# A change to a kernel

A Trainium2 kernel in raw Bass. Each change is traced through the code before it is run; then its result is given, and at the end why.

## The inputs

From the reference program:

~~~python
D_MODEL = 1024
BATCH = 1
SEQ = 1024
DEPTH = 2
DEC_BATCH = 8
DEC_SEQ = 8
PAST_LEN = 8192
PAGE_SIZE = 128
N_EVEN = (DEPTH + 1) // 2
N_ODD = DEPTH // 2
HEAD_DIM = 64
SB_HEADS = 8
SB_WIDTH = SB_HEADS * HEAD_DIM
SB_BLOCK = 128
SSM_WIDTH = D_MODEL // 2
SSM_GROUP = 16
SSM_GROUPS = SSM_WIDTH // SSM_GROUP
SSM_STATE = 64
DIL_PATTERNS = ((128, 1), (512, 4), (2048, 16))
DIL_HEADS = 4
DIL_WIDTH = DIL_HEADS * HEAD_DIM
DIL_BLOCK = 128
ML_HEADS = 4
ML_HEAD_DIM = 128
ML_WIDTH = ML_HEADS * ML_HEAD_DIM
ML_CHUNK = 64
D_FF = 4 * D_MODEL
ROPE_THETA = 10000.0
LN_EPS = 1e-5
DN_ALPHA = (2 * DEPTH) ** 0.25
DN_BETA = (8 * DEPTH) ** -0.25
EVEN_IN = 3 * SB_WIDTH + SSM_WIDTH
EVEN_OUT = SB_WIDTH + SSM_WIDTH
ODD_IN = 3 * len(DIL_PATTERNS) * DIL_WIDTH + 4 * ML_WIDTH + 2 * ML_HEADS
ODD_OUT = DIL_WIDTH + ML_WIDTH
kernel_name = "hybrid_sb_s5_dilated_mlstm_step"
~~~

The reference program's inputs, by name, type and shape:

~~~text
x_prompt: float32 [1, 1024, 1024]
x_sample: float32 [8, 8, 1024]
cache_sb_kv: float32 [1, 640, 128, 2, 8, 64]
state_ssm: float32 [1, 8, 2, 32, 64]
cache_dil0_kv: float32 [1, 8, 128, 2, 4, 64]
cache_dil1_kv: float32 [1, 8, 512, 2, 4, 64]
cache_dil2_kv: float32 [1, 8, 2048, 2, 4, 64]
state_mlstm_c: float32 [1, 8, 4, 128, 128]
state_mlstm_n: float32 [1, 8, 4, 128]
state_mlstm_m: float32 [1, 8, 4]
page_table: int32 [8, 64]
w_in_even: float32 [1, 1024, 2048]
w_out_even: float32 [1, 1024, 1024]
sb_bias: float32 [1, 8]
ssm_lambda_re: float32 [1, 32, 64]
ssm_lambda_im: float32 [1, 32, 64]
ssm_log_dt: float32 [1, 32]
ssm_b_re: float32 [1, 32, 64, 16]
ssm_b_im: float32 [1, 32, 64, 16]
ssm_c_re: float32 [1, 32, 16, 64]
ssm_c_im: float32 [1, 32, 16, 64]
ssm_d: float32 [1, 32, 16]
ssm_w_glu: float32 [1, 512, 512]
w_in_odd: float32 [1, 1024, 4360]
w_out_odd: float32 [1, 768, 1024]
mlstm_b_if: float32 [1, 2, 4]
ln_mix_g: float32 [2, 1024]
ln_mix_b: float32 [2, 1024]
ln_ffn_g: float32 [2, 1024]
ln_ffn_b: float32 [2, 1024]
ffn_w1: float32 [2, 1024, 4096]
ffn_w2: float32 [2, 4096, 1024]
~~~

## The kernel

This version passes the check below. Parts that the changes do not touch are left out, as marked.

~~~python
from contextlib import ExitStack
import numpy as np
import concourse.bass as bass
import concourse.mybir as mybir
F32 = mybir.dt.float32
I32 = mybir.dt.int32
F32R = mybir.dt.float32r
ALU = mybir.AluOpType
ACT = mybir.ActivationFunctionType
AX = mybir.AxisListType
P = 128
SEQ = 1024
DB, DS = 8, 8
# ... lines 14 to 93 left out
def turn_and_project(K, T, xH, xL, qT_at, uT_at, I, space):
    nc, io = K.nc, K.io
    w_in = io["w_in_even"][0].rearrange("(k p) n -> p k n", p=P)
    RING, PIECES, NB = 4, 4, 6
    PK = KD // PIECES
    with ExitStack() as ctx:
# ... lines 100 to 108 left out
        banks = [ctx.enter_context(nc.psum_tensor(f"pe_b{i}", [P, 512], F32)) for i in range(NB)]
# ... lines 110 to 152 left out
        def copy(eng, which, run, split_tile, split_weights):
# ... lines 154 to 157 left out
            for i, u in enumerate(units):
# ... lines 159 to 166 left out
                if kind == "T" and SLABS[s][1] is T["uT"]:
                    run(by_chunk(T["uT"], 2 * SLABS[s][2] + f)[:, :, n0 // DS:(n0 + nn) // DS],
                        banks[i % NB][:, 0:nn].rearrange("p (k t) -> p t k", t=DS))
                elif kind == "T":
                    run(SLABS[s][1][:, 2 * SLABS[s][2] + f, n0:n0 + nn], banks[i % NB][:, 0:nn])
                elif kind == "v":
                    col = HALF * SLABS[s][2]
                    run(T["v"][0:rows_of(f), f, col:col + HALF], banks[i % NB][0:rows_of(f), 0:HALF])
                else:
                    if f >= 2:
                        eng.wait_ge(kn_stored[f % 2], 16 * (f // 2))
                    run(kn[0:rows_of(f), f % 2, :], banks[i % NB][0:rows_of(f), :])
        with nc.Block() as block:
# ... lines 180 to 243 left out
            def _(pe):
# ... lines 245 to 254 left out
                for i, u in enumerate(units):
# ... lines 256 to 262 left out
                    if i >= NB:
                        pe.wait_ge(copied[i % 2], (i - NB) // 2 + 1)
                    if kind == "kn":
# ... lines 266 to 269 left out
                        for c in range(4):
                            mm = pe.transpose(banks[i % NB][0:r, c * P:(c + 1) * P], T["kT"][:, c, f * P:f * P + r], K.ident[:, :])
                    else:
                        for k in range(KD):
# ... lines 274 to 278 left out
                            for n, (p, q) in enumerate(((0, 0), (0, 1), (1, 0))):
                                mm = pe.matmul(banks[i % NB][:, 0:nn], a[p], b[q], start=(k == 0 and n == 0), stop=(k == KD - 1 and n == 2))
                    mm.then_inc(done, 1)
STEPS = NPAGES // 2
# ... lines 283 to 287 left out
NSTEP = DB // 2 * STEPS
# ... lines 289 to 327 left out
                sp.dma_start(half, self.cache[bass.ds(page, 1), :, :, :]).then_inc(self.kv_loaded[g % SLOTS][b], 16)
PIECE = 3
AHEAD = 2
def prompt_blocks():
    blocks = []
    for c in range(SBH // 2):
        for qb in (7, 0, 6, 1, 5, 2, 4, 3):
            n = qb + 1
            parts = (n + PIECE - 1) // PIECE
            hi = n
            for i in range(parts):
                lo = hi - (hi + parts - i - 1) // (parts - i)
                blocks.append((c, qb, lo, hi))
                hi = lo
    return blocks
def stick_both(K, T, I, factors):
    nc, io = K.nc, K.io
    blocks = prompt_blocks()
    NB, NU, CH = len(blocks), 2 * len(blocks), PIECE * P
    with ExitStack() as ctx:
        sb = lambda name, shape, dt=F32: ctx.enter_context(nc.sbuf_tensor("ss_" + name, shape, dt))
        more = sb("kv", [P, LOOSE, 4, 2 * HW])
        I.kv = [K.x[:, 0:4, :], K.x[:, 4:8, :]] + [more[:, i] for i in range(LOOSE)]
        kv, kv_loaded, bias, mask, hmask, sel = I.kv, I.kv_loaded, I.bias, I.mask, I.hmask, I.sel
        kT = sb("kT", [P, 4, 2, 2, PAIRS, 2])
        z, l, left = sb("z", [P, 2 * PAGE]), sb("l", [P, 2 * PAGE + 1]), sb("left", [P, 2, 2 * PAGE + 1])
        w, wT = sb("w", [P, 2, PAIRS, 2]), sb("wT", [P, 2 * PAGE])
        qbd = sb("qbd", [P, DB, 4, QUAD])
        hidden, seen = sb("hidden", [P, CH]), sb("seen", [P, CH])
        pbias, pless = sb("pbias", [P, SBH]), sb("pless", [P, SBH])
        less, none, carry0 = sb("less", [P, 1]), sb("none", [P, 1]), sb("carry0", [P, 4])
        zn, ln_ = sb("zn", [P, 4, NSMP]), sb("ln", [P, 4, NSMP])
        newacc, om = sb("newacc", [P, 4, P]), sb("om", [P, 2, P])
        pair = om[:, 0, :]
        pwT, pl, pz = sb("pwT", [P, 4, CH]), sb("pl", [P, 3, CH + 1]), sb("pz", [P, 2, CH])
        wnT = pwT[0:NSMP, 2:4, :].rearrange("p a b -> p (a b)")[:, 0:4 * P].rearrange("p (a b) -> p a b", a=4)
        turn_b = [ctx.enter_context(nc.psum_tensor(f"ss_tk{i}", [P, 4, P], F32)) for i in range(3)]
        zw = ctx.enter_context(nc.psum_tensor("ss_zw", [P, 512], F32))
        zb, wb = zw[:, 0:2 * PAGE], zw[:, 2 * PAGE:4 * PAGE]
        ob = ctx.enter_context(nc.psum_tensor("ss_ob", [P, 512], F32))
        zp = [ctx.enter_context(nc.psum_tensor(f"ss_zp{hh}", [P, 512], F32)) for hh in range(2)]
        to = ctx.enter_context(nc.psum_tensor("ss_to", [P, 512], F32))
        op = to[:, CH:CH + P]
        S = {n: K.sem("ss_" + n) for n in (
            "set", "qbd", "zn", "dve", "wn", "wnt", "wntc", "pvn", "newacc", "k_turned", "logits",
            "share", "kept", "summed", "weights", "w_turned", "wT_ready", "pv_done", "om", "sel", "out", "znc", "nkept", "nsh")}
        k_copied = [K.sem("ss_kca"), K.sem("ss_kcv")]
        p_loaded, p_logits, p_left, p_read, p_summed, p_carried, p_weights, p_turned, p_out, p_kept, p_set, p_seen, p_masks = (
            K.sem("sp_" + n) for n in ("ld", "lg", "left", "read", "sum", "car", "w", "trn", "out", "kept", "set", "seen", "masks"))
        p_copied = [K.sem("sp_tca"), K.sem("sp_tcv")]
        moved = [K.sem("sp_mva"), K.sem("sp_mvv")]
        QBD = 1 + 4
        END = STEPS - 1
        width = lambda u: P * (blocks[u // 2][3] - blocks[u // 2][2])
        first = lambda k: blocks[k][3] == blocks[k][1] + 1
        tick = lambda g: g + AHEAD
        copier = lambda u: int(first(u // 2))
        copies = lambda which, u: sum(copier(n) == which for n in range(u + 1))
        with nc.Block() as block:
            @block.sync
            def _(sp):
                sp.dma_start(pbias[:, :], io["sb_bias"][0].partition_broadcast(P)).then_inc(p_loaded, 16)
                sp.dma_start(hidden[:, CH - P:CH], io["c_strict"]).then_inc(p_loaded, 16)
                for g in range(NSTEP):
                    if g >= SLOTS:
                        sp.wait_ge(S["pv_done"], g - SLOTS + 1)
                    I.pages(sp, g)
            @block.tensor
            def _(pe):
                def turn_keys(g, j):
                    m = 4 * g + j
                    if m >= 3:
                        pe.wait_ge(k_copied[(m - 3) % 2], (m - 3) // 2 + 1)
                    if j % 2 == 0:
                        pe.wait_ge(kv_loaded[g % SLOTS][j // 2], 32 * (g // SLOTS + 1))
                    for c in range(4):
                        mm = pe.transpose(turn_b[m % 3][:, c, :], kv[g % SLOTS][:, j, c * P:(c + 1) * P], K.ident[:, :])
                    mm.then_inc(S["k_turned"], 1)
                def scores(g):
                    for which in range(2):
# ... lines 408 to 413 stand in the diff
                        for c in range(4):
                            lo = QUAD * c
                            mm = pe.matmul(zb[lo:lo + QUAD, :], qbd[:, 2 * (g // STEPS) + b, c, :],
                                           kT[:, c, b, :, :, :], start=(b == 0), stop=(b == 1))
                    mm.then_inc(S["logits"], 1)
                def turn_weights(g):
                    pe.wait_ge(S["weights"], g + 1)
                    for r in range(2):
                        mm = pe.transpose(wb[:, r * P:(r + 1) * P], w[:, r, :, :].rearrange("p q a -> p (q a)"), K.ident[:, :])
                    mm.then_inc(S["w_turned"], 1)
                def values(g):
                    s = g % STEPS
                    pe.wait_ge(S["wT_ready"], g + 1)
                    if s == 0 and g == 0:
                        pe.wait_ge(S["newacc"], 1)
                    elif s == 0:
                        pe.wait_ge(S["om"], g // STEPS)
                    for r in range(2):
                        for b in range(2):
                            for c in range(4):
                                lo = QUAD * c
                                mm = pe.matmul(ob[lo:lo + QUAD, b * P:(b + 1) * P], wT[:, r * P + lo:r * P + lo + QUAD],
                                               kv[g % SLOTS][:, 2 * b + r, HW + c * P:HW + (c + 1) * P],
                                               start=(s == 0 and r == 0 and b == 0), stop=(s == END and r == 1 and b == 1),
                                               skip_group_check=True)
                    mm.then_inc(S["pv_done"], 1)
                def gather(i):
                    pe.wait_ge(S["om"], i + 1)
                    flat = sel[:, :, :].rearrange("p a b -> p (a b)")
                    for n, part in enumerate((om[:, 0, :], om[:, 1, :], newacc[:, i, :])):
                        mm = pe.matmul(wb[:, 0:8 * DS], part, flat, start=(n == 0), stop=(n == 2))
                    mm.then_inc(S["sel"], 1)
                def prompt_scores(k):
                    c, qb, b0, b1 = blocks[k]
                    n = (b1 - b0) * P
                    if k >= 1:
                        pe.wait_ge(p_read, 2 * k)
                    for hh in range(2):
                        lo = HD * hh
                        mm = pe.matmul(zp[hh][:, 0:n], K.xT[lo:lo + HD, c, qb * P:(qb + 1) * P],
                                       T["kT"][lo:lo + HD, c, b0 * P:b1 * P], start=True, stop=True)
                    mm.then_inc(p_logits, 1)
                def prompt_turn(u):
                    k = u // 2
                    pe.wait_ge(p_weights, u + 1)
                    if u == 0:
                        pe.wait_ge(p_masks, 1)
                    if u >= 1:
                        pe.wait_ge(p_copied[copier(u - 1)], copies(copier(u - 1), u - 1))
                    if k >= 2:
                        pe.wait_ge(p_kept, k - 1)
                    for n in range(0, width(u), P):
                        mm = pe.transpose(to[:, n:n + P], pz[:, u % 2, n:n + P], K.ident[:, :])
                    mm.then_inc(p_turned, 1)
                def prompt_values(k):
                    c, qb, b0, b1 = blocks[k]
                    for which in range(2):
                        pe.wait_ge(p_copied[which], copies(which, min(2 * k + 3, NU - 1)))
                    if k >= 1:
                        pe.wait_ge(p_kept, k)
                    for i in range(b1 - b0):
                        for hh in range(2):
                            lo, h = HD * hh, 2 * c + hh
                            mm = pe.matmul(op[lo:lo + HD, :], T["v"][:, b0 + i, h * HD:(h + 1) * HD],
                                           pwT[:, (2 * k + hh) % 4, i * P:(i + 1) * P], start=(i == 0), stop=(i == b1 - b0 - 1))
                    mm.then_inc(p_out, 1)
                def turn_new():
                    pe.wait_ge(S["wn"], 1)
                    for bp in range(4):
                        mm = pe.transpose(ob[0:NSMP, bp * P:(bp + 1) * P], zn[:, bp, :], K.ident[:, :])
                    mm.then_inc(S["wnt"], 1)
                def values_new():
                    pe.wait_ge(S["wntc"], 1)
                    for bp in range(4):
                        for c in range(4):
                            lo = QUAD * c
                            mm = pe.matmul(ob[lo:lo + QUAD, bp * P:(bp + 1) * P], wnT[:, bp, lo:lo + QUAD],
                                           T["v"][0:NSMP, TT - 1, c * P:(c + 1) * P], start=True, stop=True)
                    mm.then_inc(S["pvn"], 1)
                pe.wait_ge(moved[1], 1)
                prompt_scores(0)
                pe.wait_ge(S["qbd"], QBD)
                for bp in range(4):
                    for b in range(2):
                        for c in range(4):
                            lo = QUAD * c
                            mm = pe.matmul(zb[lo:lo + QUAD, bp * NSMP:(bp + 1) * NSMP], qbd[:, 2 * bp + b, c, :],
                                           T["kT"][:, c, SEQ:NT], start=(b == 0), stop=(b == 1))
                mm.then_inc(S["zn"], 1)
                pe.wait_ge(p_loaded, 32)
                pe.transpose(to[:, 0:P], hidden[:, CH - P:CH], K.ident[:, :]).then_inc(p_seen, 1)
                pe.wait_ge(moved[0], 2)
                pe.wait_ge(moved[1], 2)
                for g in range(NSTEP + 1):
                    t = tick(g)
                    if g < NSTEP:
                        turn_keys(g, 0)
                        turn_keys(g, 1)
                    if t - 2 < NU:
                        prompt_turn(t - 2)
                    if g < NSTEP:
                        turn_keys(g, 2)
                        turn_keys(g, 3)
                    if g >= 1:
                        turn_weights(g - 1)
                    if t % 2 == 0 and t // 2 < NB:
                        prompt_scores(t // 2)
                    if t % 2 == 1 and 0 <= (t - 5) // 2 < NB:
# ... lines 522 to 532 stand in the diff
                gather(DB // 2 - 1)
            @block.vector
            def _(v):
                step = Chain(v, S["dve"])
                flat = lambda t: t.rearrange("p a b -> p (a b)")
                def copy_keys(g, j):
                    v.wait_ge(S["k_turned"], 4 * g + j + 1)
                    if g >= 1:
                        v.wait_ge(S["logits"], g)
                    v.tensor_copy(kT[:, :, j // 2, :, :, j % 2],
                                  turn_b[(4 * g + j) % 3][:, :, :].rearrange("p c (q a) -> p c a q", a=2)).then_inc(k_copied[1], 1)
                def left_before(g):
                    v.wait_ge(S["kept"], g + 1)
                    before = left[:, (g - 1) % 2, 0:1] if g % STEPS else carry0[:, g // STEPS:g // STEPS + 1]
                    v.tensor_tensor_scan(left[:, g % 2, ::-1], l[:, ::-1], none[:, 0:1].to_broadcast([P, 2 * PAGE + 1]),
                                         before, ALU.mult, ALU.add).then_inc(S["summed"], 1)
                    v.wait_ge(S["summed"], g + 1)
                def weigh(g):
                    v.wait_ge(S["share"], g + 1)
                    if g >= 1:
                        v.wait_ge(S["w_turned"], g)
                    v.tensor_tensor(w[:, :, :, :], z[:, :].rearrange("p (a q r) -> p r q a", a=2, r=2),
                                    left[:, g % 2, 1:2 * PAGE + 1].rearrange("p (a q r) -> p r q a", a=2, r=2), ALU.mult).then_inc(S["weights"], 1)
                def take_outputs(i):
                    v.wait_ge(S["pv_done"], STEPS * (i + 1))
                    if i >= 1:
                        v.wait_ge(S["sel"], i)
                    v.tensor_tensor(om[:, :, :], ob[:, 0:2 * P].rearrange("p (a b) -> p a b", a=2), hmask[:, :, :], ALU.mult).then_inc(S["om"], 1)
                def keep_outputs(i):
                    v.wait_ge(S["sel"], i + 1)
                    v.tensor_copy(K.xT[:, 0:4, SEQ + i * (2 * DS):SEQ + (i + 1) * (2 * DS)],
                                  wb[:, 0:8 * DS].rearrange("p (a b) -> p a b", a=4)).then_inc(S["out"], 1)
                def prompt_left(u):
                    n, i = width(u), u % 3
                    v.wait_ge(p_left, u + 1)
                    own = pl[:, i, CH - n:CH][:, ::-1]
                    if first(u // 2):
                        v.tensor_tensor_scan(own, own, hidden[:, CH - n:CH][:, ::-1], 1.0, ALU.mult, ALU.max).then_inc(p_summed, 1)
                    else:
                        v.wait_ge(p_carried, u - 1)
                        v.tensor_tensor_scan(own, own, none[:, 0:1].to_broadcast([P, n]), pl[:, i, CH:CH + 1],
                                             ALU.mult, ALU.add).then_inc(p_summed, 1)
                def prompt_copy(u):
                    k, n = u // 2, width(u)
                    v.wait_ge(p_turned, u + 1)
                    if k >= 2:
                        v.wait_ge(p_out, k - 1)
                    v.tensor_tensor(pwT[:, u % 4, 0:n], to[:, 0:n], seen[:, CH - n:CH], ALU.mult).then_inc(p_copied[1], 1)
                def prompt_keep(k):
                    c, qb, b0, b1 = blocks[k]
                    home = K.xT[:, c, qb * P:(qb + 1) * P]
                    v.wait_ge(p_out, k + 1)
                    if first(k):
                        v.tensor_copy(home, op).then_inc(p_kept, 1)
                    else:
                        v.wait_ge(p_kept, k)
                        v.tensor_tensor(home, home, op, ALU.add).then_inc(p_kept, 1)
                v.tensor_copy(K.xT[:, 0, :], T["qT"][:, 0, :]).then_inc(moved[1], 1)
                v.wait_ge(S["qbd"], 1)
                for hh in range(2):
                    lo = HD * hh
                    for b in range(2):
                        at = 2 * DS * b + DS * hh
                        v.tensor_copy(qbd[lo:lo + HD, b::2, :, at:at + DS],
                                      T["qT"][lo:lo + HD, :, SEQ:NT].rearrange("p c (b s) -> p b c s", b=DB)[:, b::2, :, :]).then_inc(S["qbd"], 1)
                v.memset(none[:, :], 0.0).then_inc(S["set"], 1)
                v.memset(l[:, 2 * PAGE:2 * PAGE + 1], 1.0).then_inc(S["set"], 1)
                v.wait_ge(p_loaded, 32)
                v.tensor_scalar(pless[:, :], pbias[:, :], -1.0, None, ALU.mult).then_inc(p_set, 1)
                v.wait_ge(I.loaded, 16 * I.LOADS)
                v.tensor_scalar(less[:, :], bias[:, :], -1.0, None, ALU.mult).then_inc(S["set"], 1)
                v.tensor_copy(K.xT[:, 2, :], T["qT"][:, 2, :]).then_inc(moved[1], 1)
                v.memset(hidden[:, 0:CH - P], 0.0).then_inc(p_set, 1)
                v.memset(seen[:, 0:CH - P], 1.0).then_inc(p_set, 1)
                v.wait_ge(moved[0], 2)
                v.wait_ge(moved[1], 2)
                v.memset(pl[:, :, CH:CH + 1], 1.0).then_inc(p_set, 1)
                v.wait_ge(S["zn"], 1)
                v.tensor_tensor(flat(zn[:, :, :]), zb, flat(mask[:, 1]), ALU.add).then_inc(S["znc"], 1)
                step(v.tensor_tensor(pair, hmask[:, 0, :], hmask[:, 1, :], ALU.add))
# ... lines 613 to 628 left out
                for g in range(NSTEP + 1):
# ... lines 630 to 637 left out
                    if g > STEPS and g < NSTEP and g % STEPS == 1:
# ... lines 639 to 642 left out
                    if g < NSTEP:
# ... lines 644 to 646 left out
                    if g < NSTEP:
# ... lines 648 to 651 left out
                    if g > STEPS and g < NSTEP and g % STEPS == 1:
# ... lines 653 to 657 left out
                    if t % 2 == 1 and 0 <= (t - 5) // 2 < NB:
# ... lines 659 to 663 left out
            def _(p):
# ... lines 665 to 676 left out
                for g in range(NSTEP + 1):
# ... lines 678 to 683 left out
            def _(a):
# ... lines 685 to 699 left out
                def copy_weights(g):
# ... lines 701 to 703 left out
                    a.activation(wT[:, :], wb, ACT.Copy).then_inc(S["wT_ready"], 1)
# ... lines 705 to 737 left out
                for g in range(NSTEP + 1):
# ... lines 739 to 744 left out
                    if g < NSTEP:
# ... lines 746 to 748 left out
                    if g < NSTEP:
# ... lines 750 to 793 left out
        self.K, self.I = K, I
# ... lines 795 to 945 left out
        S = {n: K.sem("s5_" + n) for n in ("h0ld", "cld", "padz", "kz", "caz", "own", "wr", "wi",
                                           "cturn", "cS", "hturn", "h0", "wturn", "bT", "kd", "KT", "xd", "xc", "cat", "ca",
                                           "tapped", "rin", "pin", "scan", "pback", "Hset", "Hn", "yd", "yc", "lastr", "fin", "fturn", "osem", "sto")}
# ... lines 949 to 1274 left out
def project_and_norm(K, tag, weights, kt, residual, gain, bias, high_part, low, ahead, given=None, high_w=None):
    nc, io = K.nc, K.io
    LAG = 2
    with ExitStack() as ctx:
# ... lines 1279 to 1291 left out
        with nc.Block() as block:
# ... lines 1293 to 1309 left out
            def _(pe):
# ... lines 1311 to 1342 left out
                def early(u):
# ... lines 1344 to 1346 left out
                    unit_of_up(pe, out_b[(u + 2) % 4], u, ahead.high, ahead.low, high_part, low).then_inc(ahead.early, 1)
                for t in range(TT + LAG):
# ... lines 1349 to 1352 left out
                    if t == TT - 1:
                        pe.wait_ge(ahead.low_set, 1)
                        early(0)
                        early(1)
                    if t == TT:
                        early(2)
                early(3)
# ... lines 1360 to 1475 left out
def feed_forward(K, tag, layer, xH, xL, first_w1, gain, bias, rows, ahead=None):
# ... lines 1477 to 1482 left out
    with ExitStack() as ctx:
# ... lines 1484 to 1527 left out
        with nc.Block() as block:
# ... lines 1529 to 1645 left out
            def _(a):
# ... lines 1647 to 1657 left out
                def body(i, c):
# ... lines 1659 to 1662 left out
                    for u in range(UP + 1):
                        if u < UP:
                            nn = THIRDS[u // KF][1]
                            if first(i, c) and u < EARLY_UNITS:
                                a.wait_ge(first_w1.early, u + 1)
# ... lines 1668 to 1972 left out
def dilated_both(K, G, g, weights, ahead):
# ... lines 1974 to 1980 left out
    before = [tile_tokens(g - 1, t).start >= tile_step(g - 1) for t in range(NTL)]
    with ExitStack() as ctx:
# ... lines 1983 to 2019 left out
        with nc.Block() as block:
# ... lines 2021 to 2037 left out
            def _(pe):
# ... lines 2039 to 2068 left out
                def scores(u):
                    lo_k = low_key(u)
                    if u >= 1:
                        pe.wait_ge(z_ready, u)
                    for h in range(DILH):
                        lo = HD * (h % 2)
                        mm = pe.matmul(z_b[:, slot(h), lo_k:], pqkT[lo:lo + HD, h // 2, u * P:(u + 1) * P],
                                       pqkT[lo:lo + HD, 2 + h // 2, (u - 1) * P + lo_k:(u + 1) * P], start=True, stop=True)
                    mm.then_inc(logits, 1)
# ... lines 2078 to 2100 left out
                for t in range(TT + 1):
                    if t < NTL:
                        scores(t)
# ... lines 2104 to 2253 left out
def last_prompt_and_rows(K, G, weights, next_weights, first_keys):
# ... lines 2255 to 2262 left out
    with ExitStack() as ctx:
# ... lines 2264 to 2280 left out
        gs, before, end_m, ends, one, m_out, wo = (row(n, [MH, NSMP]) for n in ("gs", "bf", "em", "ends", "one", "mo", "wo"))
# ... lines 2282 to 2289 left out
        with nc.Block() as block:
# ... lines 2291 to 2310 left out
            def _(pe):
                def scores(u):
                    lo_k = low_key(u)
                    if u >= 1:
                        pe.wait_ge(z_ready, u)
                    for h in range(DILH):
                        lo = HD * (h % 2)
                        mm = pe.matmul(z_b[:, slot(h), lo_k:], qkT[lo:lo + HD, h // 2, u * P:(u + 1) * P],
                                       qkT[lo:lo + HD, 2 + h // 2, (u - 1) * P + lo_k:(u + 1) * P], start=True, stop=True)
                    mm.then_inc(logits, 1)
# ... lines 2321 to 2367 left out
                for t in range(NTL + 3):
                    if t < NTL:
                        scores(t)
# ... lines 2371 to 2638 left out
def mlstm_project(K, G, first_slab):
# ... lines 2640 to 2659 left out
    early = min(i for i, u in enumerate(units) if u[1] == "kn")
    keys_done = max(i for i, u in enumerate(units) if u[1] == "k") + 1
    NB = 4
# ... lines 2663 to 2671 left out
    with ExitStack() as ctx:
# ... lines 2673 to 2675 left out
        banks = [ctx.enter_context(nc.psum_tensor(f"mp_b{i}", [P, 512], F32)) for i in range(NB)]
# ... lines 2677 to 2717 left out
        with nc.Block() as block:
# ... lines 2719 to 2762 left out
            def _(pe):
                def unit(i):
# ... lines 2765 to 2767 left out
                    if i >= NB:
                        pe.wait_ge(copied, i - NB + 1)
                    b = banks[i % NB]
# ... lines 2771 to 2787 left out
                def scores(g):
                    qk = G["qks"][g]
                    if g >= 1:
                        pe.wait_ge(lse_out, g)
                        pe.wait_ge(masked, g)
                        pe.wait_ge(probs, g)
                    for h in range(DILH):
                        lo = HD * (h % 2)
                        pe.matmul(n_b[h % 2][:, h // 2, :], qk[lo:lo + HD, h // 2, :], qk[lo:lo + HD, 2 + h // 2, :], start=True, stop=True)
                    pe.wait_ge(red, DB * (g + 1))
                    for h in range(DILH):
                        mm = pe.transpose(c_b[:, slot(h), :], s_[:, g % 2, :, :, h].rearrange("p b i -> p (b i)"), K.ident[:, :])
                    mm.then_inc(raw, 1)
# ... lines 2801 to 2840 left out
                for i in range(len(units)):
# ... lines 2842 to 2844 left out
                    if i in scores_at:
                        scores(scores_at.index(i))
# ... lines 2847 to 2854 left out
            def _(a):
                load_exp_and_ln(nc)
                def copy(i):
                    s, kind, f, n = units[i]
                    b, r = banks[i % NB], rows_of(f) if n is None else P
# ... lines 2860 to 2929 left out
                for i in range(len(units)):
                    if i == early:
# ... lines 2932 to 3005 left out
def mlstm_states(K, G, ahead):
# ... lines 3007 to 3009 left out
    NU = len(units)
    W, L, RING = MD + 1, TT - 1, 4
    STEPS = NU + 5
# ... lines 3013 to 3017 left out
    with ExitStack() as ctx:
# ... lines 3019 to 3033 left out
        bank = lambda name, shape: ctx.enter_context(nc.psum_tensor(name, shape, F32))
# ... lines 3035 to 3050 left out
        with nc.Block() as block:
# ... lines 3052 to 3092 left out
            def _(pe):
                def scores(u):
                    c, h = units[u]
                    t = slice(c * P, (c + 1) * P)
                    if u >= 1:
                        pe.wait_ge(pr, u)
                    pe.matmul(s_b[:, 0, :], mkT[:, h, t], mqT[:, h, t], start=True, stop=True).then_inc(sc, 1)
# ... lines 3100 to 3168 left out
                for s in range(STEPS):
                    if s < NU:
                        scores(s)
# ... lines 3172 to 3496 left out
class FirstChunk(Ahead):
    def __init__(self, K, layer):
# ... lines 3499 to 3503 left out
        self.high_set, self.low_set, self.early = K.sem(f"w1h_{layer}"), K.sem(f"w1l_{layer}"), K.sem(f"w1e_{layer}")
# ... lines 3505 to 3599 left out
~~~

## The check

Each version is built for the chip and then run in the instruction-level simulator with its race detector on. The run must end, and the outputs must be finite and agree with the reference within bounds. A version can fail by a data race, a semaphore race, a deadlock, NaN or inf, wrong values, a read of memory that it has not written, or a refusal by the build. The simulator fills memory that was never written with NaN and refuses most reads of bytes that still belong to an earlier tile. The race detector takes semaphore waits and drains, with what follows from them, as order. Queue order serves between TensorE's matmuls and transposes, except in the row-tile case below; on another engine it does not order a compute instruction's write after an earlier compute instruction's read, whatever the distance. It also counts as data races, when nothing orders them, two engines on one PSUM bank and 32-partition quadrant, reads included; two matmuls from different row tiles of one tiling mode into one bank and quadrant; and two Pool instructions in which different Q7 cores both read or both write the same 16 partitions, the cores being counted from each operand's start partition. A wait on an engine's compute instruction covers its earlier compute instructions. Most reads of SBUF or PSUM bytes last written under another tensor's name are refused, padding included.

## Change 1, to the kernel above

~~~diff
--- before.py
+++ after.py
@@ -408,6 +408,8 @@
                         pe.wait_ge(k_copied[which], 2 * g + 2)
                     if g == 0:
                         pe.wait_ge(S["znc"], 1)
+                    else:
+                        pe.wait_ge(S["wT_ready"], g)
                     if g >= STEPS and g % STEPS == 1:
                         pe.wait_ge(S["out"], g // STEPS)
                     for b in range(2):
@@ -522,11 +524,14 @@
                         prompt_values((t - 5) // 2)
                     if g == 0:
                         turn_new()
+                    early = t % 2 == 0 and t // 2 < NB and g < NSTEP
+                    if early:
+                        scores(g)
                     if g >= 1:
                         values(g - 1)
                     if g > STEPS and g < NSTEP and g % STEPS == 1:
                         gather(g // STEPS - 1)
-                    if g < NSTEP:
+                    if g < NSTEP and not early:
                         scores(g)
                     if g == 0:
                         values_new()
~~~

### Trace

1. Hunk 1: in `scores(g)`, for g ≥ 1, adds `pe.wait_ge(S["wT_ready"], g)`. It touches the semaphore `wT_ready`, the bank `ss_zw` (`zb`, `wb`) and `wT`.
Hunk 2: on trips with even `t`, `t // 2 < NB` and `g < NSTEP`, `scores(g)` is issued before `values(g - 1)` and `gather`. It touches `zb`, `qbd`, `kT` and the semaphores `logits`, `k_copied`, `znc`, `out`.

2. Which trips are early? `t = g + 2`, so `t` is even when g is even. In `prompt_blocks`, n = 8, 1, 7, 2, 6, 3, 5, 4 gives parts 3, 1, 3, 1, 2, 1, 2, 2, which is 15 for each c. With 8 heads NB = 60. The definitions of `SBH` and `NPAGES` are left out; 8192/128 = 64 pages would give STEPS = 32 and NSTEP = 128. Early trips are then g = 0, 2, ..., 116. From g = 118, `t // 2` = 60 and the old place is used. At g = NSTEP neither branch runs. `early` and `not early` exclude each other, so each `scores(g)` is issued once and `logits` still reaches g+1 after it.

3. Trip g = 0: the old order was `turn_new`, `scores(0)`, `values_new`, since `values` and `gather` are skipped. The new order is identical.

4. What did `values(g - 1)` give to `scores(g)`? `zw` is [P, 512] fp32, 2048 bytes, one bank. `wb` is sliced at `r * P` for two r and `wT` is `2 * PAGE` wide, so `zb` is columns 0:256 and `wb` 256:512. ScalarE reads it in `a.activation(wT[:, :], wb, ACT.Copy).then_inc(S["wT_ready"], 1)`. The Trainium skill, "PSUM — Partial Sum Buffer", states that two engines on one bank and quadrant collide even on disjoint columns. `values(g - 1)` waits `wT_ready >= (g - 1) + 1 = g`. The new wait in `scores(g)` has the same value: g = 2 waits 2, g = 64 waits 64, g = 116 waits 116. The increment sits on the reading instruction itself, so the copy of `wb` has finished before the matmuls write `zb`. On late trips the wait repeats one already passed.

5. Are the readers of `zb` from step g-1 finished? `turn_weights(g - 1)` stays ahead of the early call and waits `weights >= g`. `weigh(g - 1)` increments it after `v.wait_ge(S["share"], g)` and, through `left_before`, after `kept`. The ScalarE lines that increment `share` and `kept` are left out. The chain in front of `scores(g)` is untouched by the move.

6. The other wait in `values`: `elif s == 0: pe.wait_ge(S["om"], g // STEPS)`. For `values(g - 1)` this needs (g - 1) % 32 == 0, so g = 33, 65, 97, all odd. At g = 1 the `newacc` wait applies, also odd. Early trips are even, so no early `scores` skips these waits.

7. Does an early `scores` overtake `gather`? `gather` writes `wb[:, 0:64]` in the same bank at `g % STEPS == 1`, and `scores(g)` then waits `out >= g // STEPS` for `keep_outputs`. With STEPS even these trips are odd, and the order gather, then scores, is kept. Were STEPS odd, g = STEPS + 1 would be even and `scores` would wait for an `out` that needs the later `gather`. That case rests on the left-out `NPAGES`; 64 pages exclude it.

8. Can the earlier position block? Early `scores(g)` waits `k_copied[which] >= 2g + 2` and `wT_ready >= g`. The second was already the next wait on TensorE at that place. The first needs the key copies of step g. `copy_keys(g, j)` waits `k_turned >= 4g + j + 1`, given earlier in the trip, and `logits >= g`, given in trip g-1. The danger is a VectorE or ScalarE wait on `pv_done >= g` placed before those copies. The printed waiters are the sync queue (`g - SLOTS + 1` before `I.pages(sp, g)`) and `take_outputs(i)`, at `STEPS * (i + 1)`: 32, 64, 96 and 128. `pv_done` = 32 comes from `values(31)` in trip 32, which is early. If VectorE called `take_outputs(0)` before its key copies of step 32, a cycle would form. The VectorE loop shows two branches on `g > STEPS and g % STEPS == 1`, trips 33, 65, 97; their bodies are left out, as are the waits of `copy_weights`. `copy_weights(g)` needs `turn_weights(g)` of trip g+1, which follows `values(g - 1)` on the queue. No printed line closes a cycle.

9. Accumulation and data. `scores` uses `start=(b == 0)` in bank `ss_zw`; `values` accumulates in `ss_ob`, a different bank, so swapping them clears no bits of the open group. `scores` reads `qbd` and `kT`, `values` reads `wT` and `kv`; neither writes what the other reads. The Trainium skill, "TensorE: Matmul & The Clock Gate", states that matmuls start and end in program order. All contract over 128 partitions, so no row-tile pair arises.

10. New neighbours. After an early `scores(g)`, ScalarE may read `zb` while TensorE runs `values(g - 1)` into `ss_ob`: separate banks. The preceding `prompt_scores` writes `zp[0]`, `zp[1]`. The next TensorE write to `ss_zw` is `turn_weights(g)`, behind `weights >= g + 1`.

11. Forecast. No fault was followed to a failure. The riskiest new access is the early write of `zb` beside ScalarE's read of `wb` in one bank, closed by `pe.wait_ge(S["wT_ready"], g)`. A deadlock at trips 32, 64 or 96 through unprinted queue order remains possible but is not shown. The version is expected to pass.

Verdict before the run: it passes the check (chance of passing: 85 in 100).

### Result

The version passed the check. It also gave the right result on a Trainium2 chip.

## Why change 1 passed

A near version failed with a data race:

~~~text
PsumBankConflict: PSUM bank conflict (core 0): PE WRITE(ss_zw) and the earlier Activation READ(ss_zw) both use PSUM bank 3, partitions 0-31, and nothing orders them: the earlier instruction is Activation instruction #106 and engine PE is only synchronized with Activation instructions through #105.
Prior Instruction I-20566 : ACT Activation wait:S[ss_pv_done]>=1 out=[dt.float32@ss_wT_set:[[256, 128], [1, 256]]] in=[dt.float32@ss_zw_set+256:[[512, 128], [1, 256]], 0, 1, 0] func=ActivationFunctionType.Copy  update:S[ss_wT_ready]++1
[cut]
~~~

From that version to this one:

~~~diff
--- before.py
+++ after.py
@@ -409,4 +409,6 @@
                     if g == 0:
                         pe.wait_ge(S["znc"], 1)
+                    else:
+                        pe.wait_ge(S["wT_ready"], g)
                     if g >= STEPS and g % STEPS == 1:
                         pe.wait_ge(S["out"], g // STEPS)
~~~

`zb` and `wb` are columns 0:256 and 256:512 of `ss_zw`, a [P, 512] fp32 tensor of 2048 bytes per partition, one bank. ScalarE reads `wb` in `a.activation(wT[:, :], wb, ACT.Copy).then_inc(S["wT_ready"], 1)`. In the old order `values(g - 1)` ran first, and its `pe.wait_ge(S["wT_ready"], g + 1)`, of value g for that call, also held back `scores(g)`. An early `scores(g)` stands ahead of that wait, so it needs its own: `pe.wait_ge(S["wT_ready"], g)`.

The near version lacks that line. Its message names the copy, I-20566, reading `ss_zw` at offset 256 and incrementing `ss_wT_ready`, against a PE write in bank 3, partitions 0-31. The PE instruction is cut; it is likely the `c = 0` matmul of `scores(2)`. The copy's wait `ss_pv_done >= 1` fits `copy_weights(1)`, the copy issued for the first early trip after g = 0.

The rule comes from the Trainium skill, "PSUM — Partial Sum Buffer", and the message agrees: two engines on one bank and quadrant collide even on disjoint columns, so a semaphore must order them. The near version on a chip: not run.

The trace in hindsight. The forecast was right. Step 4 decided it: one bank, ScalarE's read of `wb`, and the new wait equal to the one in `values(g - 1)`. Step 4 inferred the left-out `PAGE`, and the message bears it out with a read of 256 columns at offset 256. Steps 2, 6 and 7 rested on left-out `SBH` and `NPAGES`; NB = 60 and STEPS = 32 were inferred, and the run does not print them. Steps 5 and 8 rested on left-out ScalarE and VectorE lines. The run ended, which settles the deadlock doubt of steps 7 and 8. The message shows one wait that step 8 lacked, `ss_pv_done >= 1` on the copy; if it belongs to `copy_weights(1)`, `values(0)` meets it in trip 1.

To carry over. When a matmul group is moved ahead of another on TensorE, list the waits of the group it overtakes and check which of them also guarded its own PSUM bank against another engine's read, disjoint columns included.
